# A change to a kernel

A Trainium2 kernel in Tile. Each change is traced through the code before it is run; then its result is given, and at the end why.

## The reference

~~~python
import math
import jax
import jax.numpy as jnp
from jax import lax
import numpy as np
D_MODEL = 1024
BATCH = 1
SEQ = 4096
DEPTH = 1
DEC_BATCH = 8
DEC_SEQ = 8
PAST_LEN = 4096
PAGE_SIZE = 128
HEAD_DIM = 64
ATTN_HEADS = D_MODEL // 128
KV_HEADS = max(1, ATTN_HEADS // 4)
Q_PER_KV = ATTN_HEADS // KV_HEADS
ATTN_DIM = ATTN_HEADS * HEAD_DIM
KV_DIM = KV_HEADS * HEAD_DIM
WINDOW = 128
ATTN_BLOCK = WINDOW
MEM_HEADS = 4
MEM_DIM = MEM_HEADS * HEAD_DIM
N_MEM = 256
CONV_DIM = D_MODEL - ATTN_DIM - MEM_DIM
CONV_W = 3
CONV_BUF = CONV_W - 1
MIX_DIM = CONV_DIM + ATTN_DIM + MEM_DIM
IN_DIM = 4 * CONV_DIM + 2 * ATTN_DIM + 2 * KV_DIM + 2 * MEM_DIM
RMS_EPS = 1e-6
kernel_name = "hymba_conv_swa_sink_memxattn_step"
def _rmsnorm(x, g):
    xf = x.astype(jnp.float32)
    r = lax.rsqrt(jnp.mean(xf * xf, axis=-1, keepdims=True) + RMS_EPS)
    return (xf * r).astype(x.dtype) * g
def _split_cols(z):
    sizes = (CONV_DIM, CONV_DIM, CONV_DIM, CONV_DIM,
             ATTN_DIM, KV_DIM, KV_DIM, ATTN_DIM, MEM_DIM, MEM_DIM)
    idx, acc = [], 0
    for s in sizes[:-1]:
        acc += s
        idx.append(acc)
    return jnp.split(z, idx, axis=-1)
def _sink_attend(q, k, v, sink, mask):
    s = jnp.einsum('...qkgd,...skd->...kgqs', q, k).astype(jnp.float32) * (HEAD_DIM ** -0.5)
    s = jnp.where(mask, s, -jnp.inf)
    sk = sink.astype(jnp.float32)[:, :, None]
    m = jnp.maximum(jnp.max(s, axis=-1), sk)
    p = jnp.exp(s - m[..., None])
    p = p / (jnp.sum(p, axis=-1) + jnp.exp(sk - m))[..., None]
    return jnp.einsum('...kgqs,...skd->...qkgd', p.astype(v.dtype), v)
def _window_prompt(q, k, v, sink):
    b, s = q.shape[0], q.shape[1]
    nb = s // ATTN_BLOCK
    qb = q.reshape(b, nb, ATTN_BLOCK, KV_HEADS, Q_PER_KV, HEAD_DIM)
    kb = k.reshape(b, nb, ATTN_BLOCK, KV_HEADS, HEAD_DIM)
    vb = v.reshape(b, nb, ATTN_BLOCK, KV_HEADS, HEAD_DIM)
    kk = jnp.concatenate([jnp.concatenate([jnp.zeros_like(kb[:, :1]), kb[:, :-1]], axis=1), kb], axis=2)
    vv = jnp.concatenate([jnp.concatenate([jnp.zeros_like(vb[:, :1]), vb[:, :-1]], axis=1), vb], axis=2)
    a = jnp.arange(ATTN_BLOCK)[:, None]
    j = jnp.arange(2 * ATTN_BLOCK)[None, :]
    diff = a + ATTN_BLOCK - j
    blk = jnp.arange(nb)[:, None, None]
    valid_key = (blk * ATTN_BLOCK + j[None] - ATTN_BLOCK) >= 0
    mask = (diff >= 0)[None] & (diff < WINDOW)[None] & valid_key
    o = _sink_attend(qb, kk, vv, sink, mask[None, :, None, None])
    return o.reshape(b, s, ATTN_DIM)
def _window_sample(q, k, v, buf_k, buf_v, sink):
    n, t = q.shape[0], q.shape[1]
    kk = jnp.concatenate([buf_k, k], axis=1)
    vv = jnp.concatenate([buf_v, v], axis=1)
    i = jnp.arange(t)[:, None]
    j = jnp.arange(WINDOW + t)[None, :]
    diff = i + WINDOW - j
    mask = (diff >= 0) & (diff < WINDOW)
    o = _sink_attend(q, kk, vv, sink, mask)
    return o.reshape(n, t, ATTN_DIM), kk[:, -WINDOW:], vv[:, -WINDOW:]
def _mem_attend(q, mk, mv):
    s = jnp.einsum('nthd,nmhd->nhtm', q, mk).astype(jnp.float32) * (HEAD_DIM ** -0.5)
    p = jax.nn.softmax(s, axis=-1)
    o = jnp.einsum('nhtm,nmhd->nthd', p.astype(mv.dtype), mv)
    return o.reshape(q.shape[0], q.shape[1], MEM_DIM)
def _layer(x, conv_buf, buf_k, buf_v, mem_k, mem_v, g_pre, g_post, w_in, conv_w, sink, w_out, prompt):
    n, t = x.shape[0], x.shape[1]
    h = _rmsnorm(x, g_pre)
    z = h @ w_in
    cb, cc, ch, cg, q, k, v, ag, mq, mg = _split_cols(z)
    u = cc * ch
    up = jnp.concatenate([conv_buf, u], axis=1)
    conv = conv_w[0] * up[:, 0:t] + conv_w[1] * up[:, 1:t + 1] + conv_w[2] * up[:, 2:t + 2]
    out_a = jax.nn.silu(cg) * cb * conv
    new_conv = up[:, -CONV_BUF:]
    q = q.reshape(n, t, KV_HEADS, Q_PER_KV, HEAD_DIM)
    k = k.reshape(n, t, KV_HEADS, HEAD_DIM)
    v = v.reshape(n, t, KV_HEADS, HEAD_DIM)
    sink_g = sink.reshape(KV_HEADS, Q_PER_KV)
    if prompt:
        o_b = _window_prompt(q, k, v, sink_g)
        new_k, new_v = k[:, -WINDOW:], v[:, -WINDOW:]
    else:
        o_b, new_k, new_v = _window_sample(q, k, v, buf_k, buf_v, sink_g)
    out_b = jax.nn.silu(ag) * o_b
    o_c = _mem_attend(mq.reshape(n, t, MEM_HEADS, HEAD_DIM), mem_k, mem_v)
    out_c = jax.nn.silu(mg) * o_c
    y = jnp.concatenate([out_a, out_b, out_c], axis=-1) @ w_out
    return x + _rmsnorm(y, g_post), new_conv, new_k, new_v
def setup_inputs(seed: int = 0) -> dict:
    key = jax.random.key(seed)
    ks = jax.random.split(key, 20)
    f32 = jnp.float32
    nrm = lambda k, shp, sc: jax.random.normal(k, shp, f32) * sc
    return {
        "x_prompt": nrm(ks[0], (BATCH, SEQ, D_MODEL), 1.0),
        "x_sample": nrm(ks[1], (DEC_BATCH, DEC_SEQ, D_MODEL), 1.0),
        "mem_prompt": nrm(ks[2], (BATCH, N_MEM, D_MODEL), 1.0),
        "cache_win_k": nrm(ks[3], (DEPTH, DEC_BATCH, WINDOW, KV_HEADS, HEAD_DIM), 1.0),
        "cache_win_v": nrm(ks[4], (DEPTH, DEC_BATCH, WINDOW, KV_HEADS, HEAD_DIM), 1.0),
        "state_conv": nrm(ks[5], (DEPTH, DEC_BATCH, CONV_BUF, CONV_DIM), 1.0),
        "cache_mem_k": nrm(ks[6], (DEPTH, DEC_BATCH, N_MEM, MEM_HEADS, HEAD_DIM), 1.0),
        "cache_mem_v": nrm(ks[7], (DEPTH, DEC_BATCH, N_MEM, MEM_HEADS, HEAD_DIM), 1.0),
        "norm_pre": 1.0 + nrm(ks[8], (DEPTH, D_MODEL), 0.05),
        "norm_post": 1.0 + nrm(ks[9], (DEPTH, D_MODEL), 0.05),
        "norm_mem": 1.0 + nrm(ks[10], (DEPTH, D_MODEL), 0.05),
        "w_in": nrm(ks[11], (DEPTH, D_MODEL, IN_DIM), D_MODEL ** -0.5),
        "conv_w": nrm(ks[12], (DEPTH, CONV_W, CONV_DIM), CONV_W ** -0.5),
        "attn_sinks": nrm(ks[13], (DEPTH, ATTN_HEADS), 0.5),
        "w_mem_kv": nrm(ks[14], (DEPTH, D_MODEL, 2 * MEM_DIM), D_MODEL ** -0.5),
        "w_out": nrm(ks[15], (DEPTH, MIX_DIM, D_MODEL), MIX_DIM ** -0.5),
    }
def reference(x_prompt, x_sample, mem_prompt, cache_win_k, cache_win_v, state_conv,
              cache_mem_k, cache_mem_v, norm_pre, norm_post, norm_mem, w_in, conv_w,
              attn_sinks, w_mem_kv, w_out):
    xp, xs = x_prompt, x_sample
    bp, m = mem_prompt.shape[0], mem_prompt.shape[1]
    wkp, wvp, cvp, mkp, mvp, wks, wvs, cvs = [], [], [], [], [], [], [], []
    for l in range(DEPTH):
        mkv = _rmsnorm(mem_prompt, norm_mem[l]) @ w_mem_kv[l]
        mk = mkv[..., :MEM_DIM].reshape(bp, m, MEM_HEADS, HEAD_DIM)
        mv = mkv[..., MEM_DIM:].reshape(bp, m, MEM_HEADS, HEAD_DIM)
        zero_buf = jnp.zeros((xp.shape[0], CONV_BUF, CONV_DIM), xp.dtype)
        xp, cb_p, k_p, v_p = _layer(xp, zero_buf, None, None, mk, mv, norm_pre[l], norm_post[l],
                                    w_in[l], conv_w[l], attn_sinks[l], w_out[l], True)
        xs, cb_s, k_s, v_s = _layer(xs, state_conv[l], cache_win_k[l], cache_win_v[l],
                                    cache_mem_k[l], cache_mem_v[l], norm_pre[l], norm_post[l],
                                    w_in[l], conv_w[l], attn_sinks[l], w_out[l], False)
        wkp.append(k_p); wvp.append(v_p); cvp.append(cb_p); mkp.append(mk); mvp.append(mv)
        wks.append(k_s); wvs.append(v_s); cvs.append(cb_s)
    return (xp, xs, jnp.stack(wkp), jnp.stack(wvp), jnp.stack(cvp), jnp.stack(mkp), jnp.stack(mvp),
            jnp.stack(wks), jnp.stack(wvs), jnp.stack(cvs))
_drawn_inputs = setup_inputs
def setup_inputs(seed=0):
    import zlib
    import numpy as np
    out = dict(_drawn_inputs(seed))
    spreads = {}
    factors = {'attn_sinks': 8.0}
    for name, (base, spread) in spreads.items():
        noise = np.random.default_rng([zlib.crc32(name.encode()), seed]).standard_normal(out[name].shape)
        drawn = base * np.exp(spread * noise) if base else spread * noise
        out[name] = jnp.asarray(drawn.astype(out[name].dtype))
    for name, factor in factors.items():
        out[name] = (out[name] * factor).astype(out[name].dtype)
    return out
~~~

## The kernel

This version passes the check below. Parts that the changes do not touch are left out, as marked.

~~~python
from contextlib import ExitStack
import concourse.bass as bass
import concourse.tile as tile
from concourse import mybir
from concourse.masks import make_identity
from concourse._compat import with_exitstack
F32 = mybir.dt.float32
F32R = mybir.dt.float32r
U8 = mybir.dt.uint8
AF = mybir.ActivationFunctionType
ALU = mybir.AluOpType
AX = mybir.AxisListType
P = 128
D = 1024
KT = D // P
KH = KT // 2
HD = 64
NS = 64
NB = 8
NT = 4096 + NS
HW = 260
NBLK = NT // (2 * HW)
CT = 256
NCH = 4096 // CT
EPS = 1e-6
SCALE = 0.125
NEG = -3.0e38
PRODUCTS = (("A11", "B11"), ("A12", "B21"), ("S2", "T2"), ("S3", "T3"), ("S1", "T1"), ("S4", "B22"), ("A22", "T4"))
NP_ = len(PRODUCTS)
PHASES = (((8, 9), (14, 15), (16, 17), (12, 13)), ((0, 1), (2, 3), (4, 5), (6, 7)), ((10, 11), (18, 19), (20, 21)))
PLAIN_BLOCKS = 2
def f(ap):
    return ap.bitcast(F32)
@with_exitstack
def hybrid_layer(ctx: ExitStack, tc: tile.TileContext, a: dict):
    nc = tc.nc
    TE, V, S, G, DMA = nc.tensor, nc.vector, nc.scalar, nc.gpsimd, nc.sync
    const = ctx.enter_context(tc.tile_pool(name="const", bufs=1))
    tiny = ctx.enter_context(tc.tile_pool(name="tiny", bufs=3))
    gpre = const.tile([P, KT], F32, name="gpre")
    S.dma_start(gpre, a["gpre"])
    ident = const.tile([P, P], F32, name="ident")
    make_identity(nc, ident)
    ones = const.tile([P, P], F32, name="ones")
    G.memset(ones, 1.0)
    mhalf = const.tile([P, 8], F32, name="mhalf")
    G.memset(mhalf, -0.5)
    gmem = const.tile([P, KT], F32, name="gmem")
    convw = const.tile([P, 2, 3], F32, name="convw")
    zs = const.tile([P, 14, NS], F32, name="zs")
    mix_s = const.tile([P, 8, NS], F32, name="mix_s")
    rowd = [tc.dram_tile([2 * HW], F32, name=f"rowd{b}") for b in range(NBLK)]
    hd = [{o: tc.dram_tile([P, KH, HW], F32, name=f"hd{b}_{o}") for o in ("B12", *(o for _, o in PRODUCTS))}
          for b in range(NBLK)]
    sd = {}
# ... lines 56 to 58 left out
    wa = ctx.enter_context(tc.tile_pool(name="wa", bufs=3 * NP_))
    pa = ExitStack()
    wb_stack = ExitStack()
    wb = wb_stack.enter_context(tc.tile_pool(name="wb", bufs=NP_, side="right"))
    psa = ExitStack()
    hxp = pa.enter_context(tc.tile_pool(name="hx", bufs=6))
    hp = pa.enter_context(tc.tile_pool(name="hp", bufs=2))
# ... lines 66 to 68 left out
    def z_pool(where, name, w=2):
        return where.enter_context(tc.tile_pool(name=name, bufs=1))
    def open_phase(ph):
        nonlocal tp, natp, pa2, pa1
        if ph == 0:
            z = [z_pool(kept_z, f"z{n}") for n in range(4)]
            natp = own.enter_context(tc.tile_pool(name="nat", bufs=2))
# ... lines 76 to 80 left out
        else:
            tp = own.enter_context(tc.tile_pool(name="t2", bufs=6))
            z = [z_pool(own, n) for n in ("z8", "z9", "y0", "y1", "z10", "y2")]
            zp[2], zp[1] = [z[0], z[1], z[4]], [z[2], z[3], z[5]]
        if ph < 2:
            tp = own.enter_context(tc.tile_pool(name=f"t{ph}", bufs=(7, 9)[ph]))
        if ph != 1:
            psa.close()
            pa2 = psa.enter_context(tc.tile_pool(name=f"pa{ph}", bufs=2, space=bass.MemoryType.PSUM))
            if ph == 2:
                pa1 = psa.enter_context(tc.tile_pool(name="pa1", bufs=1, space=bass.MemoryType.PSUM))
    tp = natp = pa2 = pa1 = None
    def accumulator(i, w, name):
        if w == 2:
            return pa2.tile([P, 2, 512], F32, tag="xy"[i % 2], name=name, bufs=2 if pa1 is None else 1)
        return pa1.tile([P, 1, 512], F32, tag="xy"[i % 2], name=name)
    def z_tile(w, name):
        pool = zp[w].pop(0)
        used[w].append(pool)
        return pool.tile([P, w, 2, HW], F32, tag="z", name=name)
    def z_done(order):
        for w in zp:
            zp[w] += [used[w][i] for i in order if i < len(used[w])]
            used[w] = []
    late = []
    def flush():
        for fn in late:
            fn()
        late.clear()
    store_queue = [G]
    def store(dst, src):
        if store_queue[0] is G:
            G.dma_start(dst, src)
        else:
            late.append(lambda: DMA.dma_start(dst, src))
    def temp(name):
        return tp.tile([P, 2 * HW if 1 in zp else 2 + 2 * HW], F32, tag="t", name=name)
    def w_slot(qi, name):
        return (wa if qi < 3 else wb).tile([P, 2, 512], F32R, tag="w", name=name)
    def w_raw(pair, o):
        return a["w_in"][pair[int(o[1]) - 1]][:, 512 * (int(o[2]) - 1) : 512 * int(o[2])]
    def w_split(w, raw):
        copy = S.copy(w[:, 0], raw)
        if store_queue[0] is DMA:
            tc.keep_in_program_order(copy)
        V.tensor_tensor(w[:, 1], raw, f(w[:, 0]), op=ALU.subtract)
    def w_load(ph, qi, o, queue=DMA):
        pair = PHASES[ph][qi]
        raw = temp(f"wr{ph}_{qi}{o}")[:, :512]
        queue.dma_start(raw, w_raw(pair, o) if o[0] == "A" else sd[pair][o])
        return raw
# ... lines 132 to 140 left out
            V.tensor_tensor(t["A22"], s1, t["A11"], op=ALU.subtract)
# ... lines 142 to 146 left out
            V.tensor_tensor(t["A12"], t["A12"], t["A22"], op=ALU.subtract)
            keep("S4", t["A12"])
    sums_of = {}
    def to_dram(pair):
        sd[pair] = {}
        def keep(o, t):
            sd[pair][o] = tc.dram_tile([P, 512], F32, name=f"sd{pair[0]}{o}")
            store(sd[pair][o], t)
        return keep
    def x_load(b, o, parts=KH):
        kh, g0 = int(o[1]) - 1, (2 * b + int(o[2]) - 1) * HW
        t = hxp.tile([P, KH, HW], F32, tag="hx", name=f"xl{b}{o}")
        g = g0
        while g < g0 + HW:
            src, off, n = (a["xt0"], g, 320) if g < 320 else (a["xt"][(g - 320) // 384], (g - 320) % 384, 384)
            w = min(n - off, g0 + HW - g)
            for k in range(0, KH, parts):
                DMA.dma_start(t[:, k : k + parts, g - g0 : g - g0 + w], src[:, KH * kh + k : KH * kh + k + parts, off : off + w])
            g += w
        return t
    RG = 104
    rows = {}
    nat, sq, after_nat = {}, [0], [14]
    row_loads, row_spreads = [], {}
    def rows_load(b, again=False):
        rows[b] = (temp(f"rb{b}")[:, : 2 * HW] if again else natp.tile([P, 2 * HW], F32, tag="rb", name=f"rb{b}"))
        DMA.dma_start(rows[b], rowd[b].partition_broadcast(P))
    def row_load(j):
        if j < 5 * NBLK:
            g = RG * j - NS
            if 2 <= j < 10 or 12 <= j < 14:
                t = (wa if j < 7 or j == 12 else wb).tile([P, 2, 512], F32, tag="w", name=f"nat{j}")
                t = nat[j] = t.rearrange("p a n -> p (a n)")
            else:
                t = nat[j] = natp.tile([P, D], F32, tag="nat", name=f"nat{j}")
            if g < 0:
                DMA.dma_start(t[:NS], a["x_s"])
                DMA.dma_start(t[NS:RG], a["x_p"][: RG - NS, :])
            else:
                DMA.dma_start(t[:RG], a["x_p"][g : g + RG, :])
    def row_step():
        j = sq[0]
# ... lines 189 to 191 left out
        if i == 0:
            nat["r"] = tiny.tile([P, 8], F32, tag="r", name=f"r{b}", bufs=2)
        r, t = nat["r"], nat.pop(j)
        S.activation(t[:RG], t[:RG], AF.Square, accum_out=r[:RG, i : i + 1])
        if j in (10, 11) or j >= 14:
            row_loads.append(after_nat[0])
            after_nat[0] += 1
        sq[0] += 1
        if i == 4:
            G.tensor_scalar(r[:RG, 0:5], r[:RG, 0:5], 1.0 / D, EPS, op0=ALU.mult, op1=ALU.add)
            G.tensor_tensor(r[:RG, 0:5], r[:RG, 0:5], mhalf[:RG, 0:5], op=ALU.pow)
            if b == PLAIN_BLOCKS:
                nat["first"] = r
                return
            G.dma_start(rowd[b].rearrange("(i p) -> p i", p=RG), r[:RG, 0:5])
            row_spreads[b] = 2 if b < PLAIN_BLOCKS else 4
    def rows_diag():
        t = nat["diag"]
        for i in range(5):
            V.tensor_scalar(t[:, RG * i : RG * (i + 1)], ident[:RG, :RG], nat["first"][:RG, i : i + 1], None, op0=ALU.mult)
    def rows_place():
        nat["diag"] = natp.tile([P, D], F32, tag="nat", name="diag")[:RG, : 2 * HW]
    def rows_product():
        acc = pa2.tile([P, 2, 512], F32, tag="y", name="rows_y", bufs=2)[:, :, :HW]
        for half in range(2):
            TE.matmul(acc[:, half], ones[:RG], nat["diag"][:, HW * half : HW * half + HW], start=True, stop=True)
        rows[PLAIN_BLOCKS] = natp.tile([P, 2 * HW], F32, tag="rb", name="rb_first")
        S.copy(rows[PLAIN_BLOCKS].rearrange("p (a n) -> p a n", a=2), acc)
    def row_queue():
        for j in row_loads:
            row_load(j)
        row_loads.clear()
        for b in [b for b, n in row_spreads.items() if n == 1]:
            rows_load(b)
        for b in list(row_spreads):
            row_spreads[b] -= 1
            if row_spreads[b] == 0:
                del row_spreads[b]
    def gain_of(o, k):
        kk = KH * (int(o[1]) - 1) + k
        return gpre[:, kk : kk + 1]
    def gain(x, o):
        for k in range(KH):
            S.mul(x[:, k], x[:, k], gain_of(o, k))
    def scale(x, b, o):
        rb = rows[b][:, HW * (int(o[2]) - 1) : HW * int(o[2])]
        V.tensor_tensor(x, x, rb.unsqueeze(1).to_broadcast([P, KH, HW]), op=ALU.mult)
        if b >= PLAIN_BLOCKS or o != "B12":
            store(hd[b][o], x)
    def t_sum(ph, b, o):
        ops = xs[ph, b]
        if o in ("T1", "T2"):
            ops[o] = hxp.tile([P, KH, HW], F32, tag="hx", name=f"x{ph}_{b}{o}")
            x, y = ("B12", "B11") if o == "T1" else ("B22", "T1")
        else:
            x, y = ("B22", "B12") if o == "T3" else ("B21", "T2")
            ops[o] = ops["B12"] if o == "T3" else ops["B21"]
        ins = V.tensor_tensor(ops[o], ops[x], ops[y], op=ALU.subtract)
        if ph == 1:
            if store_queue[0] is DMA:
                tc.keep_in_program_order(ins)
            store(hd[b][o], ops[o])
    def split(src, name):
        hi = hp.tile([P, KH, HW], F32R, tag="hi", name=f"hi{name}")
        lo = hp.tile([P, KH, HW], F32R, tag="lo", name=f"lo{name}")
        S.copy(hi, src)
        V.tensor_tensor(lo, src, f(hi), op=ALU.subtract)
        return hi, lo
    def product(w, h, bank, first=True, last=True):
        i = 0
        for k in range(KH):
            ks = slice(k * P, (k + 1) * P)
            for l, r in ((w[:, 0, ks], h[0][:, k]), (w[:, 0, ks], h[1][:, k]), (w[:, 1, ks], h[0][:, k])):
                TE.matmul(bank[:, :HW], l, r, start=first and i == 0, stop=last and i == 3 * KH - 1)
                i += 1
# ... lines 267 to 285 left out
    def flat(z):
        return z.rearrange("p a n -> p (a n)")
    def tokens(b):
        return slice(2 * HW * b, 2 * HW * (b + 1))
# ... lines 290 to 300 left out
        V.tensor_tensor(lo, z, f(hi), op=ALU.subtract)
        store(f(qd[0, idx, :, tokens(b)]), f(hi))
        store(f(qd[1, idx, :, tokens(b)]), f(lo))
    def finish_v(b, z):
        t = temp(f"v{b}")[:, : 2 * HW]
        S.copy(t, flat(z))
        if b == 0:
            S.copy(zs[:, 5, :], t[:, :NS])
        if b == NBLK - 1:
            store(a["o_vp"], t[:, 2 * HW - P :])
        store(vd[:, tokens(b)], t)
    def finish_gate(b, z, idx, zsi):
        z = flat(z)
        th = temp(f"th{b}_{idx}")[:, : 2 * HW]
        S.activation(th, z, AF.Tanh, scale=0.5)
        V.scalar_tensor_tensor(th, th, 1.0, z, op0=ALU.add, op1=ALU.mult)
        if b == 0:
            V.tensor_copy(zs[:, zsi, :], th[:, :NS])
        store(md[idx, :, tokens(b)], th)
    ub_prev, us_of = [None, None], []
    def us_load():
        for ct in range(2):
            us_of.append(tiny.tile([P, NB, 10], F32, tag="us", name=f"us{ct}", bufs=2))
            DMA.dma_start(us_of[ct][:, :, 0:2], a["convst"][ct])
    def finish_conv_gate(b, ct, zg):
        zg = flat(zg)
        th = temp(f"cth{b}_{ct}")[:, : 2 * HW]
        S.activation(th, zg, AF.Tanh, scale=0.5)
        V.scalar_tensor_tensor(zg, th, 1.0, zg, op0=ALU.add, op1=ALU.mult)
    def finish_conv(b, ct, zc, zh, zg, zb):
# ... lines 331 to 334 left out
        V.scalar_tensor_tensor(zg, zb, 0.5, zg, op0=ALU.mult, op1=ALU.mult)
# ... lines 336 to 345 left out
        ub_prev[ct] = tiny.tile([P, 2], F32, tag=f"tail{ct}", name=f"tail{b}_{ct}", bufs=2)
# ... lines 347 to 349 left out
        acc = temp(f"cacc{b}_{ct}")[:, :n]
        parts = [(ub, acc[:, ns:n], m, None)]
# ... lines 352 to 360 left out
        V.tensor_tensor(acc, acc, zg, op=ALU.mult)
# ... lines 362 to 365 left out
        jobs = []
# ... lines 367 to 389 left out
    def h_load(i):
        if i < len(steps) and steps[i][0] == 2:
            ph, b, p = steps[i]
            o = PRODUCTS[p][1]
            t = hxp.tile([P, KH, HW], F32, tag="hx", name=f"x{ph}_{b}{o}")
            DMA.dma_start(t, hd[b][o])
            xs.setdefault((ph, b), {})[o] = t
    def h_split(i):
        if i < len(steps):
            ph, b, p = steps[i]
            o = PRODUCTS[p][1]
            hs[i] = split(xs[ph, b][o], f"{ph}_{b}{o}")
    def x_of(ph, b, o, parts=KH):
        if ph == 0 or b < PLAIN_BLOCKS:
            t = x_load(b, o, parts)
        else:
            t = hxp.tile([P, KH, HW], F32, tag="hx", name=f"x{ph}_{b}{o}")
            DMA.dma_start(t, hd[b][o])
        xs.setdefault((ph, b), {})[o] = t
    def x_gain(ph, b, o):
        if ph == 0 or b < PLAIN_BLOCKS:
            gain(xs[ph, b][o], o)
    def x_scale(ph, b, o):
        if ph == 0 or b < PLAIN_BLOCKS:
            scale(xs[ph, b][o], b, o)
    def x_ready(ph, b, o):
        x_gain(ph, b, o)
        x_scale(ph, b, o)
    def next_block(ph, b, p):
# ... lines 419 to 421 left out
        jobs = []
        if nph < 2:
            jobs += {0: "B11", 3: "B21 B12", 4: "B22"} .get(p, "").split() if ph == 0 else \
                    {0: "B11", 3: "B21", 4: "B12", 5: "B22"}.get(p, "").split()
            jobs = [load(o) for o in jobs]
        if p < 3 and ph == 0:
            jobs.append(lambda: t_sum(ph, b, f"T{p + 2}"))
        if ph == 0:
            jobs.append(row_queue)
            if 1 <= p < 6:
                jobs.append(row_step)
        if p == 1 and nph == 1 and nb < PLAIN_BLOCKS:
            jobs.append(lambda: rows_load(nb, nb > 0))
        if nph < 2:
            jobs += [ready(o) for o in {4: "B11", 5: "B21 B12", 6: "B22"}.get(p, "").split()]
            if p == 6:
                jobs.append(lambda: t_sum(nph, nb, "T1"))
        return jobs
    PLAIN = (("A21", "B11", "x"), ("A11", "B11", "y"), ("A22", "B21", "x"), ("A12", "B21", "y"),
             ("A21", "B12", "x"), ("A11", "B12", "y"), ("A22", "B22", "x"), ("A12", "B22", "y"))
    raw0, zz, pending, h0, kept = {}, {}, {}, {}, {}
    def x_split(b, o, meanwhile=lambda: None):
        x = xs[0, b][o]
        h0[b, o] = hi, lo = [hp.tile([P, KH, HW], F32R, tag=n, name=f"{n}0_{b}{o}") for n in ("hi", "lo")]
        for k in range(KH):
            if k == 1:
                meanwhile()
            g = gain_of(o, k)
            S.mul(hi[:, k], x[:, k], g)
            V.scalar_tensor_tensor(lo[:, k], x[:, k], g, f(hi[:, k]), op0=ALU.mult, op1=ALU.subtract)
    def first_w(o, *qs):
        for q in qs or range(4):
            raw0[q, o] = w_load(0, q, o, S if o == "A21" else DMA)
    def first_fill(o, q, raw=None):
        ws[0, q, o] = w_slot(q, f"w0_{q}{o}")
        w_split(ws[0, q, o], raw0.pop((q, o)) if raw is None else raw)
    def first_sums(q, k):
        def again(o):
            t, w = temp(f"wa{q}{o}")[:, :512], ws[0, q, o]
            V.tensor_tensor(t, f(w[:, 0]), f(w[:, 1]), op=ALU.add)
            return t
# ... lines 463 to 472 left out
            V.tensor_tensor(t12, t12, again("S2") if q == 3 else kept[q, "S2"], op=ALU.subtract)
    def first_fills(q, *os):
        for o in os:
            first_fill(o, q, kept[q, o])
    def z_rows(b, row):
        def one(z):
            z = z.rearrange("p a b n -> p a (b n)")
            V.tensor_tensor(z, z, rows[b].unsqueeze(1).to_broadcast([P, 2, 2 * HW]), op=ALU.mult)
        return [lambda z=zz[b][q][row]: one(z) for q in range(2)]
    def plain_jobs(b, s):
        gains = lambda b, *os: [lambda o=o: x_gain(0, b, o) for o in os]
        scales = lambda b, *os: [lambda o=o: x_scale(0, b, o) for o in os]
        parts = lambda b, o: [lambda: x_split(b, o)]
        fill = lambda o: [lambda q=q: first_fill(o, q) for q in range(4)]
        sums = lambda q, k: [lambda: first_sums(q, k)]
        fills = lambda q, *os: [lambda o=o: first_fills(q, o) for o in os]
        done = lambda b, row: finish(0, b, zz[b], row)
        row = [row_step]
        return {
            (0, 0): lambda: [*fill("A11"), *parts(0, "B21")],
            (0, 1): lambda: fill("A22"),
            (0, 2): lambda: [*fill("A12"), *parts(0, "B12"), *row],
            (0, 3): lambda: [*sums(0, 0), *row, *sums(0, 1), *fills(0, "S2"), *row],
            (0, 4): lambda: [*parts(0, "B22"), *fills(0, "S3", "S1"), *row, *fills(0, "S4"), *row],
            (0, 5): lambda: [*sums(1, 0), *row, *sums(1, 1), *fills(1, "S2", "S3"), *row],
            (0, 6): lambda: [*parts(1, "B11"), *row, *fills(1, "S1", "S4"), *sums(3, 0), *row],
            (0, 7): lambda: [*row, *fills(3, "S2", "S3")],
            (1, 0): lambda: [*parts(1, "B21"), *z_rows(0, 1), *row, *row],
            (1, 1): lambda: [*z_rows(0, 0), *done(0, 1), *row, *row],
            (1, 2): lambda: [*parts(1, "B12"), *row, rows_place, *done(0, 0), *fills(3, "S1")],
            (1, 3): lambda: [lambda: rows_diag(), *sums(2, 0), *row],
            (1, 4): lambda: [lambda: rows_product(), *parts(1, "B22"), *sums(2, 1), *fills(2, "S2"),
                             *gains(2, "B11", "B21"), *row],
            (1, 5): lambda: [*fills(2, "S3", "S1", "S4"), *scales(2, "B11"), *row],
            (1, 6): lambda: [*gains(2, "B12"), *scales(2, "B21", "B12"), *row],
            (1, 7): lambda: [lambda: h_split(0), *gains(2, "B22"), *scales(2, "B22"), lambda: t_sum(0, 2, "T1"), *row,
                             *z_rows(1, 1)],
        }[b, s]()
    def plain_loads(b, s):
        if s + b == 0:
            first_w("A22")
        for j in {(0, 0): (0,), (0, 1): (1,), (0, 2): (2, 3, 4), (0, 3): (5, 6, 7), (0, 4): (8, 9, 10), (0, 5): (11,),
                  (0, 7): (12, 13)}.get((b, s), ()):
            row_load(j)
        if (b, s) == (0, 1):
            first_w("A12")
        for nb, o in {(0, 1): [(0, "B12")], (0, 2): [(0, "B22")], (0, 3): [(1, "B11")], (0, 4): [(1, "B21")],
                      (0, 6): [(1, "B12")], (0, 7): [(1, "B22")], (1, 1): [(2, "B11")], (1, 2): [(2, "B21")],
                      (1, 4): [(2, "B12")], (1, 5): [(2, "B22")]}.get((b, s), ()):
            x_of(0, nb, o)
        row_queue()
    def plain_block(b):
        banks, zz[b] = {}, [[None, None], [None, None]]
# ... lines 526 to 548 left out
    S.mul(tiny.tile([P, 8], F32, tag="mx", name="table"), mhalf, 1.0)
# ... lines 550 to 552 left out
    for _ in range(9):
# ... lines 554 to 569 left out
    mss = const.tile([P, 4], F32, name="mss")
    third = {}
    def third_start():
        keep = right.enter_context(tc.tile_pool(name="memkv", bufs=1, side="right"))
        third["mk"] = keep.tile([P, 2, 4, 256], F32R, name="mk")
        third["mkv"] = keep.tile([P, 2, 512], F32, name="mkv")
        sink, nsink = (keep.tile([P, 8], F32, name=n) for n in ("sink", "nsink"))
        third["sink"], third["nsink"] = sink, nsink
        wmask = third["wmask"] = keep.tile([P, 2, P], U8, name="wmask")
        negs = third["negs"] = keep.tile([P, 2, P], F32, name="negs")
# ... lines 580 to 584 left out
        third["pre"] = pre_stack.enter_context(tc.tile_pool(name="pre", bufs=1, side="right"))
        third["mem"] = mem_stack.enter_context(tc.tile_pool(name="mem", bufs=3, side="right"))
        third["ps"] = psa.enter_context(tc.tile_pool(name="psm", bufs=2, space=bass.MemoryType.PSUM))
        tc.keep_in_program_order(DMA.dma_start(gmem, a["gmem"]))
    def mem_load(k):
        xm = third["mem"].tile([P, 256], F32, tag="xm", name=f"xm{k}")
        DMA.dma_start(xm, a["memt"][:, k, :])
        wm = third["mem"].tile([P, 512], F32, tag="wm", name=f"wm{k}")
        DMA.dma_start(wm, a["wmem"][:, k, :])
        third[k] = xm, wm
    def mem_row_sums(i):
        m, c = divmod(i, 2)
        t = temp(f"mnat{i}")[:, :512]
        DMA.dma_start(t, a["mem_n"][m * P : (m + 1) * P, 512 * c : 512 * c + 512])
        S.activation(t, t, AF.Square, accum_out=mss[:, i : i + 1])
    def mem_rms():
        V.tensor_tensor(mss[:, 0:4:2], mss[:, 0:4:2], mss[:, 1:4:2], op=ALU.add)
        V.tensor_scalar(mss[:, 0:4:2], mss[:, 0:4:2], 1.0 / D, EPS, op0=ALU.mult, op1=ALU.add)
        G.tensor_tensor(mss[:, 0:4:2], mss[:, 0:4:2], mhalf[:, 0:2], op=ALU.pow)
    def mem_product(k):
        if k == 0:
            third["acc"] = [third["ps"].tile([P, 512], F32, tag="m", name=f"mem_acc{m}") for m in range(2)]
        xm, wm = third.pop(k)
        S.mul(xm, xm, gmem[:, k : k + 1])
        for m in range(2):
            TE.matmul(third["acc"][m], xm[:, m * P : (m + 1) * P], wm, start=k == 0, stop=k == KT - 1)
    def mem_out():
        for m in range(2):
            o = third["mkv"][:, m, :]
            V.tensor_scalar(o, third["acc"][m], mss[:, 2 * m : 2 * m + 1], None, op0=ALU.mult)
            store(a["o_memk"][m * P : (m + 1) * P, :], o[:, 0:256])
            store(a["o_memv"][m * P : (m + 1) * P, :], o[:, 256:512])
    def mem_keys():
        mk, mkv = third["mk"], third["mkv"]
        t = third["ps"].tile([P, 512], F32, tag="m", name="mkt").rearrange("p (j m k) -> p j m k", j=2, m=2)
# ... lines 620 to 631 left out
        jobs = []
# ... lines 633 to 651 left out
    def next_load(nph, q, o, dst=None):
        if dst is None:
            raws[q, o] = w_load(nph, q, o)
        else:
            raws[q, o] = dst
            DMA.dma_start(dst, w_raw(PHASES[nph][q], o) if o[0] == "A" else sd[PHASES[nph][q]][o])
    def next_fill(nph, q, o):
        ws[nph, q, o] = w_slot(q, f"w{nph}_{q}{o}")
        w_split(ws[nph, q, o], raws.pop((q, o)))
    def next_loads(o, rows_place=False):
        jobs = []
        for h in range(2):
            def pair(h=h):
                t = natp.tile([P, D], F32, tag="nat", name=f"wn{h}{o}") if rows_place else None
                for j in range(2):
                    next_load(1, 2 * h + j, o, t[:, 512 * j : 512 * j + 512] if rows_place else None)
            jobs.append(pair)
        return jobs
    def next_fills(o):
        return [lambda q=q: next_fill(1, q, o) for q in range(4)]
    wo, wo_raw = [[None, None] for _ in range(KT)], {}
    def wo_load(j):
        k, h = divmod(j, 2)
        wo_raw[j] = temp(f"wor{j}")[:, :512]
        DMA.dma_start(wo_raw[j], a["w_out"][k][:, 512 * h : 512 * h + 512])
    def wo_split(j):
        k, h = divmod(j, 2)
        wo[k][h] = wa.tile([P, 2, 512], F32R, tag="w", name=f"wo{k}_{h}")
        w_split(wo[k][h], wo_raw.pop(j))
    last = NBLK - 1
    SWITCH = {(0, last - 1, 6): lambda: next_loads("A11", True),
              (0, last, 1): lambda: [*next_fills("A11"), *next_loads("A12"), *next_loads("S2", True)],
              (0, last, 3): lambda: [*next_fills("A12"), *next_fills("S2")],
              (1, 0, 0): lambda: next_loads("S3"),
              (1, 0, 1): lambda: next_loads("S1"),
              (1, 0, 2): lambda: [*next_fills("S3"), *next_loads("S4")],
              (1, 0, 3): lambda: [*next_fills("S1"), *next_loads("A22")],
              (1, 0, 4): lambda: next_fills("S4"),
              (1, 0, 5): lambda: next_fills("A22")}
# ... lines 691 to 761 left out
    def open_attention():
# ... lines 763 to 767 left out
        ps = ctx.enter_context(tc.tile_pool(name="ps", bufs=1, space=bass.MemoryType.PSUM))
        mixp = ctx.enter_context(tc.tile_pool(name="mixp", bufs=2))
        vp = att.enter_context(tc.tile_pool(name="vp", bufs=5))
        wp = att.enter_context(tc.tile_pool(name="wp", bufs=3))
        xp = att.enter_context(tc.tile_pool(name="xp", bufs=2))
        kp = att.enter_context(tc.tile_pool(name="kp", bufs=1))
        qp = att.enter_context(tc.tile_pool(name="qp", bufs=1))
    ps = mixp = qp = wp = xp = vp = kp = yp = None
    att = ctx.enter_context(ExitStack())
    def psum(tag, name):
        return ps.tile([P, 512], F32, tag=tag, name=name, bufs={"z": 3, "s": 2, "t": 2}.get(tag, 1))
    class Pipe:
        def __init__(self):
            self.waiting, self.new, self.first, self.second, self.third = [], [], [], [], []
        def add(self, pair):
            left, right, both = pair
            self.waiting += [(left, None), (right, both)]
        def start(self):
            for both in self.third:
                both()
            self.third, self.second = [], self.first
            for u, both in self.second:
                next(u, None)
                if both is not None:
                    self.third.append(both)
            self.first, self.new = self.new, []
            if self.waiting:
                self.new = [self.waiting.pop(0)]
                next(self.new[0][0])
        def drain(self):
            while self.waiting or self.new or self.first or self.third:
                self.start()
    def both_values(o, left, right):
        n = len(left)
        for i in range(n):
            for half, steps in enumerate((left, right)):
                v, p = steps[i]
                cs = slice(64 * half, 64 * half + 64)
                TE.matmul(o[cs], v[:, cs], p, start=i == 0, stop=i == n - 1, tile_position=(0, 64 * half))
    class Chunk:
        def __init__(self, c):
            self.c = c
            self.t0 = NS + CT * c
            self.ts = slice(self.t0, self.t0 + CT)
        def place(self, odd):
            return third["pre"] if self.c == 0 else odd if self.c % 2 else qp
        def load_keys(self):
            c, t0 = self.c, self.t0
            self.kst = self.place(kp).tile([P, 4, P + CT], F32R, tag="k", name=f"kst{c}")
            lo = P if c == 0 else 0
            if c == 0:
                G.memset(f(self.kst[:, :, 0:P]), 0.0)
            for kvh in range(2):
                for half in range(2):
                    G.dma_start(self.kst[half * 64 : half * 64 + 64, 2 * kvh : 2 * kvh + 2, lo:],
                                  qd[:, 0, kvh * 64 : kvh * 64 + 64, t0 - P + lo : t0 + CT].rearrange("a p n -> p a n"))
            self.vT = self.place(kp).tile([P, CT], F32, tag="vT", name=f"vT{c}")
            DMA.dma_start(self.vT, vd[:, self.ts])
        def load_queries(self):
            self.q = self.place(qp).tile([P, 12, CT], F32R, tag="q" if self.c == 0 or self.c % 2 else "q2", name=f"q{self.c}")
            for part in range(2):
                for hh in range(2):
                    half = hh if part == 0 else 1 - hh
                    G.dma_start(self.q[half * 64 : half * 64 + 64, hh::2, :],
                                  qd[part, 1:7, hh * 64 : hh * 64 + 64, self.ts].rearrange("j p n -> p j n"))
        def load_mix(self):
            self.mix = (yp if self.c % 3 == 2 else mixp).tile([P, KT, CT], F32, tag="mix", name=f"mix{self.c}", bufs=1 if self.c % 3 == 2 else 2)
            DMA.dma_start(self.mix, md[:, :, self.ts].rearrange("k p n -> p k n"))
        def values(self, vt_prev):
            self.vts = [vt_prev]
            for i in range(2):
                t = psum("t", f"vtp{self.c}_{i}")
                TE.transpose(t[:, 0:P], self.vT[:, i * P : i * P + P], ident)
                vt = vp.tile([P, P], F32, tag="v", name=f"vt{self.c}_{i}")
                S.copy(vt, t[:, 0:P])
                self.vts.append(vt)
        def pairs(self):
            w, x = [self.window_pair(i) for i in range(2)], [self.cross_pair(i) for i in range(2)]
            return [*w, *x] if self.c == 0 else [w[0], x[0], w[1], x[1]]
        def cross_pair(self, j):
            pts = [[], []]
            def both():
                o = psum("pv", f"xo{self.c}_{j}")[:, :CT]
                both_values(o, *([(third["mkv"][:, kt, 256 + j * P : 256 + (j + 1) * P], pts[hh][kt]) for kt in range(2)]
                                 for hh in range(2)))
                gate = self.mix[:, 2 + j, :]
                V.tensor_tensor(gate, gate, o, op=ALU.mult)
            return *(self.cross_unit(2 * j + hh, pts[hh]) for hh in range(2)), both
        def cross_unit(self, h, pts):
            c, nb = self.c, CT // P
            q = self.q[:, h]
            p = xp.tile([P, nb, 256], F32, tag="p", name=f"xp{c}_{h}")
            mx, nm, den, rd = (tiny.tile([P, 4], F32, tag=n, name=f"x{n}{c}_{h}") for n in ("mx", "nm", "den", "rd"))
# ... lines 861 to 872 left out
            for kt in range(2):
# ... lines 874 to 876 left out
                pt = xp.tile([P, CT], F32, tag="xpt", name=f"xpt{c}_{h}_{kt}", bufs=6)
                (S.copy if kt else V.tensor_copy)(pt, t[:, :CT])
                pts.append(pt)
        def window_pair(self, i):
            steps = [[], []]
            def both():
                o = psum("pv", f"wo{self.c}_{i}")
                both_values(o, *steps)
                gate = self.mix[:, 4:8, i * P : i * P + P]
                V.tensor_tensor(gate, gate, o.rearrange("p (h q) -> p h q", h=4), op=ALU.mult)
            return *(self.window_unit(i, kvh, steps[kvh]) for kvh in range(2)), both
        def window_unit(self, i, kvh, steps):
            b = 2 * self.c + i
            first = b == 0
            sm = wp.tile([P, 4, P], F32, tag="sm", name=f"sm{b}_{kvh}", bufs=2)
# ... lines 892 to 900 left out
            mx = tiny.tile([P, 4], F32, tag="mx", name=f"wmx{b}_{kvh}")
            V.tensor_reduce(mx, sm, axis=AX.X, op=ALU.max)
            nm = tiny.tile([P, 4], F32, tag="nm", name=f"wnm{b}_{kvh}")
            V.scalar_tensor_tensor(nm, mx, -SCALE, third["nsink"][:, 4 * kvh : 4 * kvh + 4], op0=ALU.mult, op1=ALU.min)
            es = tiny.tile([P, 4], F32, tag="es", name=f"wes{b}_{kvh}")
            V.tensor_tensor(es, nm, third["sink"][:, 4 * kvh : 4 * kvh + 4], op=ALU.add)
            S.activation(es, es, AF.Exp)
            den = tiny.tile([P, 4], F32, tag="den", name=f"wden{b}_{kvh}")
# ... lines 909 to 912 left out
            rd = tiny.tile([P, 4], F32, tag="rd", name=f"wrd{b}_{kvh}")
# ... lines 914 to 916 left out
            yield 1
            t = psum("t", f"wt{b}_{kvh}")
            for hh in range(4):
                TE.transpose(t[:, hh * P : (hh + 1) * P], sm[:, hh, :], ident)
            pt = wp.tile([P, 512], F32, tag="pt", name=f"wpt{b}_{kvh}")
            S.copy(pt, t)
            p3 = pt.rearrange("p (h q) -> p h q", h=4)
            if not first:
                pv = wp.tile([P, 512], F32, tag="pv", name=f"wpv{b}_{kvh}")
                G.affine_select(pv.rearrange("p (h q) -> p h q", h=4), p3, pattern=[[0, 4], [-1, P]], compare_op=ALU.is_gt,
                                fill=0.0, base=0, channel_multiplier=1)
                steps.append((self.vts[i], pv))
            G.affine_select(p3, p3, pattern=[[0, 4], [1, P]], compare_op=ALU.is_ge, fill=0.0, base=0, channel_multiplier=-1)
            steps.append((self.vts[i + 1], pt))
    pipe = Pipe()
    def chunk_load(c):
        if c < NCH:
            chunks[c] = Chunk(c)
            chunks[c].load_keys()
            chunks[c].load_queries()
    def transpose_to(dst, srcs, name):
        t = psum("t", name)
        off = 0
        for s_, r in srcs:
            TE.transpose(t[:r, off : off + P], s_, ident)
            off += P
        S.copy(dst, t[: srcs[0][1], :off])
    def sample_mem(sp, bh):
        nb = NB // 2
        km = sp.tile([P, 2, nb, 256], F32, tag="km", name=f"skm{bh}")
        vm = sp.tile([P, 2, nb, 256], F32, tag="vm", name=f"svm{bh}")
# ... lines 948 to 951 left out
        qb = sp.tile([P, 2, nb, 32], F32, tag="qb", name=f"sqm{bh}")
# ... lines 953 to 964 left out
        mx, nm, den, rd = (tiny.tile([P, 4], F32, tag=n, name=f"sm{n}{bh}") for n in ("mx", "nm", "den", "rd"))
        V.tensor_reduce(mx[:, 0:1], s, axis=AX.X, op=ALU.max)
        V.tensor_scalar(nm[:, 0:1], mx[:, 0:1], -SCALE, None, op0=ALU.mult)
        p = sp.tile([P, 256], F32, tag="p", name=f"smp{bh}")
        S.activation(p, s, AF.Exp, bias=nm[:, 0:1], scale=SCALE, accum_out=den[:, 0:1])
# ... lines 970 to 972 left out
        pt = sp.tile([P, 2, P], F32, tag="pt", name=f"smpt{bh}")
# ... lines 974 to 981 left out
        on = sp.tile([P, 256], F32, tag="on", name=f"smon{bh}")
# ... lines 983 to 996 left out
    def sample_window(sp):
        kc = sp.tile([P, NB, P], F32, name="skc")
        vc = sp.tile([P, NB, P], F32, name="svc")
        DMA.dma_start(kc, a["cwk"])
        DMA.dma_start(vc, a["cwv"])
        msk = sp.tile([P, 4, 192], U8, name="smask")
        neg = sp.tile([P, 4, 192], F32, name="sneg")
        DMA.dma_start(neg, a["smask"])
        scol = sp.tile([P, 2], F32, name="scol")
        DMA.dma_start(scol[:, 0:1], a["sinkcol"])
        qb = sp.tile([P, NB, 64], F32, name="sqw")
# ... lines 1008 to 1017 left out
        vn = sp.tile([64, P], F32, name="svn")
        transpose_to(vn, [(zs[:, 5, :], 64)], "svnt")
        sm = sp.tile([P, 4, 192], F32, name="ssm")
        for half in range(2):
# ... lines 1022 to 1032 left out
        mx = tiny.tile([P, 4], F32, tag="mx", name="swmx")
        V.tensor_reduce(mx, sm, axis=AX.X, op=ALU.max)
        nm = tiny.tile([P, 4], F32, tag="nm", name="swnm")
        V.tensor_scalar(nm, mx, -SCALE, scol[:, 1:2], op0=ALU.mult, op1=ALU.min)
        es = tiny.tile([P, 4], F32, tag="es", name="swes")
        S.activation(es, nm, AF.Exp, bias=scol[:, 0:1])
        den = tiny.tile([P, 4], F32, tag="den", name="swden")
        for i in range(4):
            S.activation(sm[:, i, :], sm[:, i, :], AF.Exp, bias=nm[:, i : i + 1], scale=SCALE, accum_out=den[:, i : i + 1])
        V.tensor_tensor(den, den, es, op=ALU.add)
        rd = tiny.tile([P, 4], F32, tag="rd", name="swrd")
# ... lines 1044 to 1047 left out
        pt = sp.tile([P, 4, P], F32, name="swpt")
        transpose_to(pt.rearrange("p a b -> p (a b)"), [(sm[:, i, 0:P], P) for i in range(4)], "swt0")
        ptn = sp.tile([64, 4, P], F32, name="swptn")
# ... lines 1051 to 1071 left out
    for c in range(2):
# ... lines 1073 to 1075 left out
        for i in range(8 * c, 8 * c + 8):
# ... lines 1077 to 1080 left out
            if i == 9:
                pre_stack.close()
                yp = ctx.enter_context(tc.tile_pool(name="yp", bufs=2, side="right"))
# ... lines 1084 to 1086 left out
    gpost = wa.tile([P, 2, 512], F32, tag="w", name="gpost").rearrange("p a n -> p (a n)")
    DMA.dma_start(gpost, a["gpost"].partition_broadcast(P))
    G.tensor_scalar(gpost, gpost, float(D) ** 0.5, None, op0=ALU.mult)
    class Block:
        def __init__(self, b):
            self.b, self.m = b, NS if b == 32 else P
        def load(self):
            b, m = self.b, self.m
            self.xr = yp.tile([P, D], F32, tag="xr", name=f"xr{b}")
            DMA.dma_start(self.xr[:m], a["x_s"] if b == 32 else a["x_p"][b * P : (b + 1) * P, :])
        def split(self):
            parts = lambda n: wa.tile([P, 2, 512], F32R, tag="w", name=n).rearrange("p a (b n) -> p (a b) n", n=P)
# ... lines 1099 to 1110 left out
        def run(self, last, start):
            b, m = self.b, self.m
            yn = yp.tile([P, D], F32, tag="yn", name=f"yn{b}", bufs=1)
            dst = a["o_ys"] if b == 32 else a["o_yp"][b * P : (b + 1) * P, :]
            st = tiny.tile([P, 4], F32, tag="ms", name=f"yst{b}")
# ... lines 1116 to 1146 left out
    def run(i, start):
        if i + 1 < len(blocks) and blocks[i + 1].b != 32:
            blocks[i + 1].split()
        if i + 2 < len(blocks):
            blocks[i + 2].load()
        if blocks[i].b == 32:
            blocks[i].split()
        blocks[i].run(i == len(blocks) - 1, start)
# ... lines 1155 to 1159 left out
        def start(c=c, n=n):
            pipe.start()
            n[0] += 1
            if n[0] == 1:
                chunk_load(c + 1)
            if n[0] == 5 and c + 1 < NCH:
                chunks[c + 1].load_mix()
# ... lines 1167 to 1171 left out
    sm = ctx.enter_context(tc.tile_pool(name="smem", bufs=1))
    sw = ctx.enter_context(tc.tile_pool(name="swin", bufs=1))
    mem_parts, window_parts = [sample_mem(sm, 0), sample_mem(sm, 1)], sample_window(sw)
    def start():
        next(window_parts, None)
        for _ in range(2):
            if mem_parts and next(mem_parts[0], 1) == 1:
                mem_parts.pop(0)
# ... lines 1180 to 1184 left out
    for _ in window_parts:
# ... lines 1186 to 1188 left out
_OUTS = {
# ... lines 1190 to 1193 left out
def _layout(np, i):
    x_p = i["x_prompt"][0]
    x_s = i["x_sample"].reshape(64, 1024)
    def tr(x):
        return x.T.reshape(8, 128, -1).transpose(1, 0, 2)
# ... lines 1199 to 1216 left out
    rows = np.concatenate([cat(256), 768 + cat(256)] + [256 + q for q in pair])
# ... lines 1218 to 1225 left out
    o["sinkcol"] = np.tile(np.repeat(i["attn_sinks"][0], 8), 2).reshape(128, 1)
# ... lines 1227 to 1236 left out
    row = np.arange(128)
# ... lines 1238 to 1245 left out
def kernel(**inputs):
# ... lines 1247 to 1254 left out
    for name, arr in lay.items():
        arrays[f"in_{name}"] = arr
        args[name] = nc.dram_tensor(f"in_{name}", arr.shape, _mybir.dt.from_np(arr.dtype), kind="ExternalInput").ap()
    for name, shape in _OUTS.items():
        args[name] = nc.dram_tensor(name, shape, _mybir.dt.float32, kind="ExternalOutput").ap()
# ... lines 1260 to 1264 left out
    def new_rows(i):
        return kn[:, i].reshape(2, 64, 8, 8).transpose(2, 3, 0, 1)
# ... lines 1267 to 1281 left out
~~~

## The check

Each version is built for the chip and then run in the instruction-level simulator with its race detector on. The run must end, and the outputs must be finite and agree with the reference within bounds. A version can fail by a data race, a semaphore race, a deadlock, NaN or inf, wrong values, a read of memory that it has not written, or a refusal by the build. The simulator fills memory that was never written with NaN and refuses most reads of bytes that still belong to an earlier tile. Tile gives a tile its slot at its first write; tiles of one tag take their slots in the order in which the code first writes them, while other ready work may be reordered; a deadlock over slots is found when the kernel is built. The race detector takes semaphore waits and drains, with what follows from them, as order. Queue order serves between TensorE's matmuls and transposes, except in the row-tile case below; on another engine it does not order a compute instruction's write after an earlier compute instruction's read, whatever the distance. It also counts as data races, when nothing orders them, two engines on one PSUM bank and 32-partition quadrant, reads included; two matmuls from different row tiles of one tiling mode into one bank and quadrant; and two Pool instructions in which different Q7 cores both read or both write the same 16 partitions, the cores being counted from each operand's start partition. A wait on an engine's compute instruction covers its earlier compute instructions. Most reads of SBUF or PSUM bytes last written under another tensor's name are refused, padding included.

## Change 1, to the kernel above

~~~diff
--- before.py
+++ after.py
@@ -48,7 +48,8 @@
     gmem = const.tile([P, KT], F32, name="gmem")
     convw = const.tile([P, 2, 3], F32, name="convw")
     zs = const.tile([P, 14, NS], F32, name="zs")
-    mix_s = const.tile([P, 8, NS], F32, name="mix_s")
+    diag = const.tile([P, 2 * HW], F32, name="mix_s")
+    mix_s = diag[:, : 8 * NS].rearrange("p (k n) -> p k n", n=NS)
     rowd = [tc.dram_tile([2 * HW], F32, name=f"rowd{b}") for b in range(NBLK)]
     hd = [{o: tc.dram_tile([P, KH, HW], F32, name=f"hd{b}_{o}") for o in ("B12", *(o for _, o in PRODUCTS))}
           for b in range(NBLK)]
@@ -190,7 +191,7 @@
             return
         b, i = divmod(j, 5)
         if i == 0:
-            nat["r"] = tiny.tile([P, 8], F32, tag="r", name=f"r{b}", bufs=2)
+            nat["r"] = tiny.tile([P, 8], F32, tag="r", name=f"r{b}", bufs=3)
         r, t = nat["r"], nat.pop(j)
         S.activation(t[:RG], t[:RG], AF.Square, accum_out=r[:RG, i : i + 1])
         if j in (10, 11) or j >= 14:
@@ -200,23 +201,22 @@
         if i == 4:
             G.tensor_scalar(r[:RG, 0:5], r[:RG, 0:5], 1.0 / D, EPS, op0=ALU.mult, op1=ALU.add)
             G.tensor_tensor(r[:RG, 0:5], r[:RG, 0:5], mhalf[:RG, 0:5], op=ALU.pow)
+            if b in (0, PLAIN_BLOCKS):
+                nat["factors"] = r
             if b == PLAIN_BLOCKS:
-                nat["first"] = r
                 return
             G.dma_start(rowd[b].rearrange("(i p) -> p i", p=RG), r[:RG, 0:5])
-            row_spreads[b] = 2 if b < PLAIN_BLOCKS else 4
+            if b > 0:
+                row_spreads[b] = 2 if b < PLAIN_BLOCKS else 4
     def rows_diag():
-        t = nat["diag"]
         for i in range(5):
-            V.tensor_scalar(t[:, RG * i : RG * (i + 1)], ident[:RG, :RG], nat["first"][:RG, i : i + 1], None, op0=ALU.mult)
-    def rows_place():
-        nat["diag"] = natp.tile([P, D], F32, tag="nat", name="diag")[:RG, : 2 * HW]
-    def rows_product():
-        acc = pa2.tile([P, 2, 512], F32, tag="y", name="rows_y", bufs=2)[:, :, :HW]
+            V.tensor_scalar(diag[:RG, RG * i : RG * (i + 1)], ident[:RG, :RG], nat["factors"][:RG, i : i + 1], None, op0=ALU.mult)
+    def rows_product(b):
+        acc = pa2.tile([P, 2, 512], F32, tag="y", name=f"rows_y{b}", bufs=2)[:, :, :HW]
         for half in range(2):
-            TE.matmul(acc[:, half], ones[:RG], nat["diag"][:, HW * half : HW * half + HW], start=True, stop=True)
-        rows[PLAIN_BLOCKS] = natp.tile([P, 2 * HW], F32, tag="rb", name="rb_first")
-        S.copy(rows[PLAIN_BLOCKS].rearrange("p (a n) -> p a n", a=2), acc)
+            TE.matmul(acc[:, half], ones[:RG], diag[:RG, HW * half : HW * half + HW], start=True, stop=True)
+        rows[b] = natp.tile([P, 2 * HW], F32, tag="rb", name=f"rb{b}")
+        S.copy(rows[b].rearrange("p (a n) -> p a n", a=2), acc)
     def row_queue():
         for j in row_loads:
             row_load(j)
@@ -427,7 +427,7 @@
         if p < 3 and ph == 0:
             jobs.append(lambda: t_sum(ph, b, f"T{p + 2}"))
         if ph == 0:
-            jobs.append(row_queue)
+            jobs.insert(0, row_queue)
             if 1 <= p < 6:
                 jobs.append(row_step)
         if p == 1 and nph == 1 and nb < PLAIN_BLOCKS:
@@ -496,12 +496,12 @@
             (0, 4): lambda: [*parts(0, "B22"), *fills(0, "S3", "S1"), *row, *fills(0, "S4"), *row],
             (0, 5): lambda: [*sums(1, 0), *row, *sums(1, 1), *fills(1, "S2", "S3"), *row],
             (0, 6): lambda: [*parts(1, "B11"), *row, *fills(1, "S1", "S4"), *sums(3, 0), *row],
-            (0, 7): lambda: [*row, *fills(3, "S2", "S3")],
-            (1, 0): lambda: [*parts(1, "B21"), *z_rows(0, 1), *row, *row],
+            (0, 7): lambda: [lambda: rows_diag(), *row, *fills(3, "S2", "S3")],
+            (1, 0): lambda: [lambda: rows_product(0), *parts(1, "B21"), *z_rows(0, 1), *row, *row],
             (1, 1): lambda: [*z_rows(0, 0), *done(0, 1), *row, *row],
-            (1, 2): lambda: [*parts(1, "B12"), *row, rows_place, *done(0, 0), *fills(3, "S1")],
+            (1, 2): lambda: [*parts(1, "B12"), *row, *done(0, 0), *fills(3, "S1")],
             (1, 3): lambda: [lambda: rows_diag(), *sums(2, 0), *row],
-            (1, 4): lambda: [lambda: rows_product(), *parts(1, "B22"), *sums(2, 1), *fills(2, "S2"),
+            (1, 4): lambda: [lambda: rows_product(2), *parts(1, "B22"), *sums(2, 1), *fills(2, "S2"),
                              *gains(2, "B11", "B21"), *row],
             (1, 5): lambda: [*fills(2, "S3", "S1", "S4"), *scales(2, "B11"), *row],
             (1, 6): lambda: [*gains(2, "B12"), *scales(2, "B21", "B12"), *row],
@@ -681,13 +681,13 @@
     last = NBLK - 1
     SWITCH = {(0, last - 1, 6): lambda: next_loads("A11", True),
               (0, last, 1): lambda: [*next_fills("A11"), *next_loads("A12"), *next_loads("S2", True)],
-              (0, last, 3): lambda: [*next_fills("A12"), *next_fills("S2")],
-              (1, 0, 0): lambda: next_loads("S3"),
-              (1, 0, 1): lambda: next_loads("S1"),
-              (1, 0, 2): lambda: [*next_fills("S3"), *next_loads("S4")],
-              (1, 0, 3): lambda: [*next_fills("S1"), *next_loads("A22")],
-              (1, 0, 4): lambda: next_fills("S4"),
-              (1, 0, 5): lambda: next_fills("A22")}
+              (0, last, 3): lambda: [*next_fills("A12"), *next_fills("S2"), *next_loads("S3")],
+              (0, last, 5): lambda: next_fills("S3"),
+              (1, 0, 0): lambda: next_loads("S1"),
+              (1, 0, 1): lambda: next_loads("S4"),
+              (1, 0, 2): lambda: [*next_fills("S1"), *next_loads("A22")],
+              (1, 0, 3): lambda: next_fills("S4"),
+              (1, 0, 4): lambda: next_fills("A22")}
     def input_projection():
         for i, (ph, b, p) in enumerate(steps):
             if ph > 0 and b == 0 and p == 0:
@@ -922,7 +922,7 @@
             S.copy(pt, t)
             p3 = pt.rearrange("p (h q) -> p h q", h=4)
             if not first:
-                pv = wp.tile([P, 512], F32, tag="pv", name=f"wpv{b}_{kvh}")
+                pv = wp.tile([P, 512], F32, tag="pv", name=f"wpv{b}_{kvh}", bufs=2)
                 G.affine_select(pv.rearrange("p (h q) -> p h q", h=4), p3, pattern=[[0, 4], [-1, P]], compare_op=ALU.is_gt,
                                 fill=0.0, base=0, channel_multiplier=1)
                 steps.append((self.vts[i], pv))
~~~

### Trace

1. Hunks in order.
- `diag` becomes a const tile [128, 520] F32 named `mix_s`; `mix_s` is a view of its first 512 columns.
- The tiny tag `r` goes from 2 to 3 slots.
- `nat["first"]` becomes `nat["factors"]`, also set for b = 0, and `row_spreads[0]` is no longer set.
- `rows_place` and the natp `diag` tile go. `rows_product(b)` uses psum tag `y` and natp tag `rb`.
- `row_queue` moves to the front of the phase 0 jobs.
- Plain jobs (0,7), (1,0), (1,2) and (1,4) change.
- `SWITCH` moves S3 into the last block of phase 0, and S1, S4 and A22 one step earlier.
- The wp tag `pv` goes from 3 to 2 slots.

2. The shared buffer. `8 * NS` = 512 and 2·260 = 520, so the view fits. `rows_diag` writes rows 0..103, columns 104i..104i+103 for i = 0..4, which is all 520. `rows_product` reads `diag[:RG, 0:260]` and `[:RG, 260:520]`, exactly the written bytes. VectorE writes SBUF fp32 and TensorE reads it, both legal. The name stays one tensor's.
Can something else write `mix_s` between the two uses? Phase 0 holds tiles 8, 9, 14–17, 12, 13: memory gate, attention gate, k and v. Printed `finish_v` and `finish_gate` put their samples into `zs`, whose 14 entries match the 14 non-conv tiles. The conv tiles 0–7 belong to phase 1, after the second diag product. The direct writes of `mix_s` in `finish_conv` and the sample code are left out, but that code runs later, and a view of a tracked tile carries its write-after-read waits.

3. Are the factors the right ones? Row steps by job: (0,2) 1, (0,3) 2, (0,4) 2, so j = 4 closes at (0,4) and `factors` = r0. (0,5) and (0,6) give j = 5..8. At (0,7) `rows_diag()` comes first, then j = 9 for b = 1, which does not touch `factors`. (1,0) gives 10, 11; (1,1) gives 12, 13; (1,2) gives 14, so `factors` = r2. (1,3) runs `rows_diag` first, then j = 15. Both readings are correct. r2 is first written at (1,0), r3 at (1,3) after r2's reads were issued; three slots hold r0, r1, r2, and r3 takes r0's.

4. Values. Column 104i + p of the diagonal holds r[p, i] at partition p, and the ones product broadcasts it to 128 partitions. That is the same order as `rowd[b].rearrange("(i p) -> p i")`. Zeros of `ident` times finite factors stay zero. K = 104, N = 260, one bank per half, each with `start=True`. The second `rows_diag` overwrites what block 0's matmuls read, which Tile orders.

5. Who needs `rows[0]` now that its DMA load is gone? `z_rows(0, 1)` at (1,0) stands after `rows_product(0)`, and `z_rows(0, 0)` at (1,1). The lambda body looks up `rows[b]` when called. `x_split` uses gains only. Phase 1 reloads with `rows_load(0, False)` from `rowd[0]`, and the `G.dma_start(rowd[b]...)` still runs for b = 0. Closed.

6. The `rb` slots (2). rb0 is written at (1,0). After j = 9 at (0,7), `row_spreads[1] = 2`; the queue at (1,0) makes it 1 and at (1,1) loads rb1. rb2 comes at (1,4), by which time rb0's last read was issued at (1,1), while rb1 waits for block 1's rows. First-write order rb0, rb1, rb2 gives rb2 the slot of rb0. rb3: j = 19 is at (1,7), spread 4, loaded at block 2, p = 3; rb2's scales ended at (1,7). No cycle.

7. PSUM for `rows_product(0)`. Tag `y` has two slots of two banks. At (1,0) the running accumulators are `x` (`"A21", "B11", "x"`); block 0's `y` accumulators finished at s = 7, block 1's begin at s = 1. At (1,4) the picture is the same: `y` finished at s = 3 and begins again at s = 5. Could an eviction sit behind `S.copy(rows[b])` on ScalarE while the matmul waits for that eviction? The eviction lines in `plain_block` are left out. The same question at (1,4) has the same parity, although the block boundary itself cannot be seen. This stays a small residue.

8. Natural-row slots. Without the diag tile, `nat` holds 14 and 15, then 16 after j = 14 and 17 after j = 15; each load follows the activation that frees its slot. Moving `row_queue` ahead of the x loads puts a DMA needing `nat` or `rb` before one needing `hx`. The former waits only on work issued in earlier steps: for rb4, loaded at block 3 p = 2, the scales of rb2 ended at (1,7). DMA queue order can close no cycle there.

9. The switch. NBLK = 4160/520 = 8, last = 7. All 28 weight slots (21 + 7) are full in phase 0. Filling S3 at (0,7,5) needs product 3's four slots, freed after (0,7,3). S1 at (1,0,2) and S4 at (1,0,3) need products 4 and 5 of block 7; A22 at (1,0,4) needs product 6. Each precedes its phase 1 use at p = 3, 4, 5, 6.
Temps: in `t0` (7 slots) A12 holds four from p = 1 to p = 3, is filled, then S3 holds four from p = 3 to p = 5. Three remain for finish temps, whose stores go through G. In `t1` (9) S1 and S4 make 8, plus the `rb1` temp makes 9 at (1,0,1), the same peak as S3 and S1 made before. Later A22 follows S1's fill. No raw crosses the pool change: S3 is loaded and consumed inside phase 0.

10. Are S3, S1 and S4 in `sd` by then? `next_loads("S2")` at (0,7,1) already needs `sd[pair]`. The times of the `w_sums` calls are left out. S3 is wanted two steps after S2, and its DRAM store, once coded, is tracked. A missing key would stop the build, but no printed line points to one.

11. `pv` with 2 slots. `Pipe.start` runs the `third` list's `both()` first, then the second stage of one unit. U0's second stage is at start 2, U1's at 3, `both` at start 4, then U2's second stage in that same start. At most two `pv` are unread, and the matmuls that free them are coded before U2's transposes. The third allocation therefore waits on earlier work only. With window pairs and cross pairs alternating, the distance is larger. `first` skips `pv` altogether.

12. Space. `diag` adds 32 bytes and `r` adds 32 bytes per partition; attention loses 2048. The growth is small and the total cannot be formed.

13. Weighing. No certain fault is met. The riskiest new access is `rows_product(0)` at (1,0): its `diag` is closed by `rows_diag` at (0,7), and its bank is closed by `y` being idle until s = 1. The remaining doubts are the hidden eviction order, the `sd` keys and 64 bytes of SBUF. The forecast is that the version passes.

Verdict before the run: it passes the check (chance of passing: 82 in 100).

### Result

The version passed the check.

## Why change 1 passed

A near version produced NaN or inf:

~~~text
NonfiniteError: rowd0_78 has 66560 nan elements, 100%
~~~

From that version to this one:

~~~diff
--- before.py
+++ after.py
@@ -204,7 +204,9 @@
             if b in (0, PLAIN_BLOCKS):
                 nat["factors"] = r
+            if b == PLAIN_BLOCKS:
                 return
             G.dma_start(rowd[b].rearrange("(i p) -> p i", p=RG), r[:RG, 0:5])
-            row_spreads[b] = 2 if b < PLAIN_BLOCKS else 4
+            if b > 0:
+                row_spreads[b] = 2 if b < PLAIN_BLOCKS else 4
     def rows_diag():
         for i in range(5):
~~~

The easiest place to break is the early `return` after the factor sums. Block 0 now takes its factors on chip through `rows_diag` and `rows_product(0)`, so storing them to `rowd[0]` can look unnecessary. Phase 1 still reads that tensor: `if p == 1 and nph == 1 and nb < PLAIN_BLOCKS:` queues `rows_load(nb, nb > 0)`, whose DMA is `rowd[b].partition_broadcast(P)`.

In the near version `return` stood directly under `if b in (0, PLAIN_BLOCKS):`. Block 0 therefore left before `G.dma_start(rowd[b]...)`. The message fits exactly: `rowd0_78` has 66560 NaN elements, 128 partitions times 520, all of an unwritten tensor as the broadcast reads it.

The passing version puts `if b == PLAIN_BLOCKS:` before the `return`, so only block 2 skips the store. That is sound because `x_of` in phase 1 loads `hd[b][o]` for blocks from 2 on, and `x_scale` then needs no factors. With the store restored, `if b > 0:` keeps block 0 from the phase 0 reload, which `rows_product(0)` replaces. Leaving that guard out by itself was not run.

The deciding rule is in the check: the simulator fills memory that was never written with NaN. The code supplies the missing writer.

The trace in hindsight. The forecast was right. Step 5 decided it: it named the phase 1 `rows_load(0, False)` and the store that still runs for b = 0, which is exactly what the near version lost. Step 7 rested on the left-out eviction lines of `plain_block`, and step 10 on the unseen `w_sums` calls. The pass settles the doubts about eviction order, the `sd` keys and the 64 added bytes of SBUF.

To carry over. When a value kept on chip replaces a reload from DRAM in one phase, list every later phase that still loads the DRAM copy. Then check that no widened early `return` skips its store for that block.
